# A change to a kernel

A Trainium2 kernel in Tile. Each change is traced through the code before it is run; then its result is given, and at the end why.

## The inputs

From the reference program:

~~~python
D_MODEL = 1024
BATCH = 1
SEQ = 256
DEPTH = 2
N_MIXERS = 2
N_RET_LAYERS = (DEPTH + 1) // 2
N_MLA_LAYERS = DEPTH // 2
MIX_WIDTH = D_MODEL
MEM_LEN = 256
MEM_HEADS = 4
MEM_HEAD_DIM = 64
MEM_WIDTH = MEM_HEADS * MEM_HEAD_DIM
TOK_WIDTH = MIX_WIDTH - MEM_WIDTH
RET_HEADS = 6
RET_DK = 128
RET_DV = TOK_WIDTH // RET_HEADS
RET_CHUNK = 128
RET_IN = 4 * TOK_WIDTH + MEM_WIDTH
MLA_HEADS = 6
MLA_NOPE = 64
MLA_ROPE = 32
MLA_DV = TOK_WIDTH // MLA_HEADS
MLA_Q_RANK = 256
MLA_KV_RANK = 128
MLA_IN = MLA_Q_RANK + MLA_KV_RANK + MLA_ROPE + MEM_WIDTH
MLA_SCALE = (MLA_NOPE + MLA_ROPE) ** -0.5
Q_BLOCK = 128
D_FF = 2816
FFN_RES_WEIGHT = 0.5
ROPE_THETA = 10000.0
NORM_EPS = 1e-6
MIX_WIDTH_2 = D_MODEL
ATTN_HEADS = 8
ATTN_HEAD_DIM = 64
ATTN_DIM = ATTN_HEADS * ATTN_HEAD_DIM
CONV_DIM = D_MODEL // 4
CONV_WIDTH = 3
POOL_WINDOWS = (2, 4, 8, 16)
N_POOL_GROUPS = len(POOL_WINDOWS)
POOL_DIM = D_MODEL // 4
POOL_GD = POOL_DIM // N_POOL_GROUPS
RMS_EPS = 1e-6
def setup_inputs(seed=0):
    out = dict(first_inputs(seed))
    for name, value in second_inputs(seed + 1).items():
        if name != "x":
            out[name + "_2"] = value
    return out
def setup_inputs(seed=0):
    import zlib
    import numpy as np
    out = dict(_drawn_inputs(seed))
    spreads = {}
    factors = {'mem_norm': 6.028,
     'ret_head_norm': 7.554,
     'mla_q_norm': 4.536,
     'mla_kv_norm': 3.075,
     'pool_scale_2': 3.431}
    for name, (base, spread) in spreads.items():
        noise = np.random.default_rng([zlib.crc32(name.encode()), seed]).standard_normal(out[name].shape)
        drawn = base * np.exp(spread * noise) if base else spread * noise
        out[name] = __import__('jax').numpy.asarray(drawn.astype(out[name].dtype))
    for name, factor in factors.items():
        out[name] = (out[name] * factor).astype(out[name].dtype)
    return out
~~~

## The kernel

This version passes the check below. Parts that the changes do not touch are left out, as marked.

~~~python
import math
from contextlib import ExitStack
import concourse.bass as bass
import concourse.tile as tile
from concourse import mybir
from concourse.masks import make_identity
from concourse._compat import with_exitstack
F32 = mybir.dt.float32
F32R = mybir.dt.float32r
BF16 = mybir.dt.bfloat16
I32 = mybir.dt.int32
AF = mybir.ActivationFunctionType
# ... lines 13 to 15 left out
P = 128
D = 1024
KD = 8
S = 256
FF = 2816
NJ = FF // 256
EPS = 1e-6
NEG = -1.0e30
CH = 2048
# ... lines 25 to 31 stand in the diff
M2_ORDER = (3, 2, 0, 1)
@with_exitstack
def tile_kernel(ctx: ExitStack, tc: tile.TileContext, a: dict, out: bass.AP):
    nc = tc.nc
    V, A, G, TE = nc.vector, nc.scalar, nc.gpsimd, nc.tensor
    const = ctx.enter_context(tc.tile_pool(name="const", bufs=1))
    wraw = ctx.enter_context(tc.tile_pool(name="wraw", bufs=RAW))
    wsp = ctx.enter_context(tc.tile_pool(name="wsp", bufs=RING))
    st = ctx.enter_context(tc.tile_pool(name="st", bufs=6))
    txp = ctx.enter_context(tc.tile_pool(name="txp", bufs=2))
    psG = ctx.enter_context(tc.tile_pool(name="psG", bufs=2, space=PSUM))
    psT = ctx.enter_context(tc.tile_pool(name="psT", bufs=2, space=PSUM))
    psA = ctx.enter_context(tc.tile_pool(name="psA", bufs=1, space=PSUM))
    def f32(ap):
        return ap.bitcast(F32)
# ... lines 47 to 49 left out
    def add(key, parts, held=False):
        plan.append((key, parts, held))
    def plan_rows(key, w, lo, n, k0, nk, held=False):
        add(key, [((nk, n), 0, kpn(w)[:, k0:k0 + nk, lo:lo + n])], held)
# ... lines 54 to 56 left out
    def plan_gu(b, l, f, j):
        for hf in range(2):
            ks = slice(4 * hf, 4 * hf + 4)
            cs = slice(256 * j, 256 * j + 256)
# ... lines 61 to 69 left out
    def plan_dn(b, l, f, j, held=False):
# ... lines 71 to 87 left out
    def plan_ret():
        w = a["ret_w_in"][0]
        def blocks(name, lo):
            for hf in range(2):
                plan_rows(("ret", name, 0, hf), w, lo, 512, 4 * hf, 4)
            plan_rows(("ret", name, 1, 0), w, lo + 512, 256, 0, 8)
# ... lines 94 to 96 left out
        plan_rows(("ret", "qm"), w, 3072, 256, 0, 8)
        blocks("v", 1536)
        blocks("g", 2304)
        plan_out("ret_o", a["w_o"][0], RET_ORDER)
    def plan_mla():
        w = a["mla_w_in"][0]
# ... lines 103 to 112 stand in the diff
        for hf in range(2):
            plan_rows(("m2", "v", hf), w, 1024, 512, 4 * hf, 4)
        for name, lo in (("q0", 0), ("k0", 512), ("q1", 256), ("k1", 768),
                         ("p", 2304), ("c", 1792), ("h", 2048), ("b", 1536)):
            plan_rows(("m2", name), w, lo, 256, 0, 8)
# ... lines 118 to 131 left out
    ring, held = [], []
# ... lines 133 to 144 left out
        t = wraw.tile([P, CH], F32, tag="raw", name="raw")
        n = chunk_cols(i)
        for dims, pos, src in plan[i][1]:
# ... lines 148 to 156 left out
    def emit_unit():
# ... lines 158 to 166 left out
            split_t[i] = (where.tile([P, CH], F32R, tag="hi", name="hi", bufs=bufs),
                          where.tile([P, CH], F32R, tag="lo", name="lo", bufs=bufs))
        hi, lo = split_t[i]
# ... lines 170 to 172 left out
        cs = slice(c0, c1)
        A.copy(hi[:, cs], r[:, cs])
        V.tensor_tensor(out=lo[:, cs], in0=r[:, cs], in1=f32(hi[:, cs]), op=ALU.subtract)
# ... lines 176 to 184 left out
    def pump(units):
        cols = 1024 * units
        while cols > 0 and (cur["col"] or may_start()):
            emit_unit()
            cols -= cur["unit"]
    class Chunk:
        def __init__(self, key):
            i = cur["take"]
            assert plan[i][0] == key, (plan[i][0], key)
            cur["take"] += 1
            while cur["split"] <= i:
                assert cur["col"] or may_start(), key
                emit_unit()
            self.i, self.key = i, key
            self.hi, self.lo = split_t.pop(i)
            self.n = self.hi.shape[1]
        def free(self):
            released.add(self.i)
    def tform(po, xh, xl, k, t, ch, kk, cols, start, stop):
        ts = slice(P * t, P * t + P)
        if len(ch.hi.shape) == 4:
            wh = ch.hi[:, kk].rearrange("p s b -> p (s b)")
            wl = ch.lo[:, kk].rearrange("p s b -> p (s b)")
        else:
            wh, wl = ch.hi[:, kk, cols], ch.lo[:, kk, cols]
# ... lines 210 to 221 stand in the diff
        cs = slice(P * m, P * m + P)
        for k in range(KD):
            TE.matmul(po, lhsT=ch.hi[:, k, cs], rhs=xh[:, k, :], start=k == 0, stop=False)
            TE.matmul(po, lhsT=ch.hi[:, k, cs], rhs=xl[:, k, :], start=False, stop=False)
            TE.matmul(po, lhsT=ch.lo[:, k, cs], rhs=xh[:, k, :], start=False, stop=k == KD - 1)
    def out_part(acc, lh, ll, ch, k0, t, start, stop):
        ts = slice(P * t, P * t + P)
        cols = [slice(512 * n, 512 * n + 512) for n in range(2)]
        groups = [(n,) for n in range(2)] if stop else [(0, 1)]
        for ns in groups:
            for kk in range(ch.n):
# ... lines 233 to 237 left out
                for n in ns:
                    TE.matmul(acc[:, n, :], lhsT=lw, rhs=ch.hi[:, kk, cols[n]], start=False, stop=s1)
    def acc_tile(t):
        return psA.tile([P, 2, 512], F32, tag=f"acc{t}", name=f"acc{t}")
    def g_tile():
        return psG.tile([P, 512], F32, tag="g", name="g")
    def t_tile():
        return psT.tile([P, 512], F32, tag="tr", name="tr")
    def transpose(o, i):
        TE.transpose(o, i, ident[0:i.shape[0], 0:i.shape[0]])
    def split_to(hi, lo, src):
# ... lines 249 to 256 stand in the diff
    mhalf = const.tile([P, 8], F32, name="mhalf")
    gT = const.tile([P, KD, 25], F32, name="gT")
    sT = const.tile([P, 2, 16], F32, name="sT")
    cosr = const.tile([P, 2, 64], F32, name="cosr")
    sinr = const.tile([P, 2, 64], F32, name="sinr")
    cosm = const.tile([P, 2, 16], F32, name="cosm")
    sinm = const.tile([P, 2, 16], F32, name="sinm")
# ... lines 264 to 274 stand in the diff
        A.activation(junk, src, AF.Square, scale=1.0 / 32.0, accum_out=ms)
        return rsq(ms, name)
    def tx(t, src, gcol, xh, xl):
        ts = slice(P * t, P * t + P)
        for g in range(2):
            tr = t_tile()
            for i in range(4):
                k = 4 * g + i
                transpose(tr[:, P * i:P * i + P], src[:, P * k:P * k + P])
            tmp = txp.tile([P, 4, P], F32, tag="txtmp", name="txtmp", bufs=2)
            V.tensor_tensor(
                out=tmp, in0=tr.rearrange("p (k n) -> p k n", k=4),
                in1=gT[:, 4 * g:4 * g + 4, gcol:gcol + 1].to_broadcast([P, 4, P]), op=ALU.mult)
            split_to(xh[:, 4 * g:4 * g + 4, ts], xl[:, 4 * g:4 * g + 4, ts], tmp)
    def next_x(gcol):
        def fn(t):
# ... lines 291 to 296 stand in the diff
    def post(t, acc, weight, last=False):
        sc = math.sqrt(1.0 / (D * weight * weight))
        ms = st.tile([P, 2], F32, tag="ms2", name="ms2")
        m1 = st.tile([P, 1], F32, tag="m1", name="m1")
        r = st.tile([P, 1], F32, tag="rpost", name="rpost")
        fg = txp.tile([P, D], F32, tag="fg", name="fg", bufs=2)
        cols = [slice(512 * n, 512 * n + 512) for n in range(2)]
        for n in range(2):
            A.activation(junk[:, cols[n]], acc[:, n, :], AF.Square, scale=sc, accum_out=ms[:, n:n + 1])
            if n == 1:
                V.scalar_tensor_tensor(out=m1, in0=ms[:, 0:1], scalar=EPS / (weight * weight), in1=ms[:, 1:2],
# ... lines 308 to 317 left out
    def turn(src, nk, *dsts):
        n = src.shape[0]
        tr = t_tile()
        for k in range(nk):
            transpose(tr[:, n * k:n * k + n], src[:, P * k:P * k + P])
        tr = tr[:, 0:n * nk].rearrange("p (k r) -> p k r", k=nk)
        for dst, ks, rs in dsts:
# ... lines 325 to 328 left out
        A.dma_start(out=rows[0][0:12, :], in_=a["norm_g_2"].rearrange("l r d -> (l r) d"))
        for r0, n, src in ((CONV, 256, a["conv_w_2"].rearrange("l w c -> (l w) c")), (PSC, 256, a["pool_scale_2"]),
                           (QN, 256, a["mla_q_norm"]), (KVN, 128, a["mla_kv_norm"]),
                           (HN, 128, a["ret_head_norm"].rearrange("o h d -> (o h) d")),
                           (NS, D, a["mem_norm"].rearrange("(o d) -> o d", o=1))):
            A.dma_start(out=rows[1][r0:r0 + src.shape[0], 0:n], in_=src)
    def rest_of_rows():
        turn(rows[0][0:12, :], KD, (gT[:, :, 12:24], slice(0, KD), slice(0, 12)))
        turn(rows[1][0:NS + 1, :], KD, (sT, slice(0, 2), slice(0, NS)), (gT[:, :, 24:25], slice(0, KD), slice(NS, NS + 1)))
    with tc.tile_pool(name="pool0", bufs=1) as pool0:
# ... lines 339 to 341 left out
        A.dma_start(out=row, in_=a["norm_gains"].rearrange("l r d -> (l r) d"))
        emit_dma()
        nc.sync.dma_start(out=xs[1], in_=a["x"][0, P:S, :])
        emit_dma()
        V.memset(warm, 0.0)
# ... lines 347 to 352 stand in the diff
    def rope_tables(pool):
        A.dma_start(out=lgd, in_=a["ret_log_decay"].rearrange("o w h -> (o w h)").partition_broadcast(P))
        posi = pool.tile([P, 2], I32, name="posi", bufs=1)
        for t in range(2):
            A.dma_start(out=posi[:, t:t + 1], in_=a["positions"][0:1, P * t:P * t + P].rearrange("o p -> p o"))
        posf = pool.tile([P, 2], F32, name="posf", bufs=1)
        invf = pool.tile([P, 80], F32, name="invf", bufs=1)
        for i in range(64):
            G.memset(invf[:, i:i + 1], 1.0 / (10000.0 ** (2 * i / 128)))
# ... lines 362 to 369 stand in the diff
            magic = 12582912.0
            V.tensor_scalar(kk_, ang, 1.0 / TWO_PI, None, op0=ALU.mult)
            V.tensor_scalar(kk_, kk_, magic, None, op0=ALU.add)
            V.tensor_scalar(kk_, kk_, magic, None, op0=ALU.subtract)
            rem, parts = TWO_PI, []
            for _ in range(3):
                e = math.floor(math.log2(rem))
                c = math.floor(rem / 2.0 ** (e - 7)) * 2.0 ** (e - 7)
                parts.append(c)
                rem -= c
            parts.append(rem)
# ... lines 381 to 388 left out
            A.activation(sinm, ang[:, :, 64:80], AF.Sin)
            A.activation(cosr, kk_[:, :, 0:64], AF.Sin)
            A.activation(cosm, kk_[:, :, 64:80], AF.Sin)
        return rest
    def ffn(b, l, f, tx1, nxt, last=False, extra=None):
        row = 6 * l + (1 if f == 0 else 5)
        key = (b, l, f)
        with tc.tile_pool(name="ffn", bufs=2) as pool:
            cur["held"] = pool
            held.clear()
            load_pgain(row, b)
# ... lines 400 to 435 stand in the diff
                if j not in dc:
                    dc[j] = Chunk(("dn",) + key + (j,))
                if acc[t] is None:
                    acc[t] = acc_tile(t)
                out_part(acc[t], ah[j], al[j], dc[j], 0, t, j == 0, j == NJ - 1)
                if t == 1:
# ... lines 442 to 465 stand in the diff
                    load_rows()
# ... lines 467 to 481 stand in the diff
            dn(NJ - 3, 1, 0)
            dn(NJ - 2, 1, 0)
            if not last:
                nxt(0)
            dn(NJ - 1, 1, 0)
            post(1, acc[1], 0.5, last)
            cur["held"] = None
    def out_proj(key, mixh, mixl, order, nxt, before=None, fill=None):
        acc = [acc_tile(t) for t in range(2)]
        ch = [Chunk((key, order[0]))]
# ... lines 492 to 502 left out
        for i in range(1, 4):
            if i == 3:
                nxt(0)
                pump(4)
            out_part(acc[1], mixh, mixl, ch[i], 2 * order[i], 1, False, i == 3)
            ch[i].free()
        post(1, acc[1], 1.0)
        pump(4)
    class Memory:
        def __init__(self, l, pool, ep):
# ... lines 513 to 534 stand in the diff
        def kblk(self, m):
            if m == 0:
                self.c = Chunk(("mem", self.l, "k"))
                self.po = g_tile()
            block_s(self.po[:, S * m:S * m + S], self.c, m, self.h, self.lo)
            if m == 1:
                self.c.free()
                A.copy(self.kT, self.po.rearrange("p (m s) -> p m s", m=2))
    class MemAttn:
        def __init__(self, mem, qmT, scale, pool, tag, bufs, mixh, mixl):
            self.mem, self.qmT, self.scale, self.pool, self.tag, self.bufs = mem, qmT, scale, pool, tag, bufs
            self.mix = (mixh, mixl)
            self.p, self.pT = {}, {}
        def s(self, t):
            po = acc_tile(t)
            for pr in range(2):
                for e in range(2):
                    rs = slice(64 * e, 64 * e + 64)
                    TE.matmul(po[:, e, S * pr:S * pr + S], lhsT=self.qmT[rs, pr, P * t:P * t + P],
                              rhs=self.mem.kT[rs, pr, :], start=True, stop=True)
            nm = st.tile([P, 4], F32, tag="nm", name="nm")
            V.tensor_reduce(out=nm, in_=po.rearrange("p e (r s) -> p (e r) s", r=2), axis=AX.X, op=ALU.max)
            sc = self.scale[t]
            sm = st.tile([P, 4], F32, tag="sm", name="sm")
            if sc is None:
                V.tensor_scalar(nm, nm, -0.125, None, op0=ALU.mult)
                sc = 0.125
            else:
                V.tensor_scalar(nm, nm, sc, -1.0, op0=ALU.mult, op1=ALU.mult)
            p = self.pool.tile([P, 4, S], F32, tag=self.tag, name="mp", bufs=self.bufs)
            for h in range(4):
                A.activation(p[:, h, :], po[:, h // 2, S * (h % 2):S * (h % 2) + S], AF.Exp,
                             bias=nm[:, h:h + 1], scale=sc, accum_out=sm[:, h:h + 1])
            V.reciprocal(sm, sm)
            for h in range(4):
                V.tensor_scalar(p[:, h, :], p[:, h, :], sm[:, h:h + 1], None, op0=ALU.mult)
            self.p[t] = p
        def tr(self, t):
            p = self.p.pop(t)
            pT = self.pool.tile([P, 2, 4, P], F32, tag=self.tag, name="mpT", bufs=self.bufs)
            for m in range(2):
                q = t_tile()
                for h in range(4):
                    transpose(q[:, P * h:P * h + P], p[:, h, P * m:P * m + P])
                A.copy(pT[:, m], q.rearrange("p (h n) -> p h n", h=4))
            self.pT[t] = pT
        def o(self, t):
            pT = self.pT.pop(t)
            po = t_tile()
            for h in range(4):
                e, pr = h // 2, h % 2
                for m in range(2):
                    TE.matmul(po[64 * e:64 * e + 64, P * pr:P * pr + P],
                              lhsT=self.mem.v[:, m, P * pr + 64 * e:P * pr + 64 * e + 64],
                              rhs=pT[:, m, h, :], start=m == 0, stop=m == 1)
            ts = slice(P * t, P * t + P)
            split_to(self.mix[0][:, 6:8, ts], self.mix[1][:, 6:8, ts],
                     po[:, 0:2 * P].rearrange("p (k n) -> p k n", k=2))
    def retention(tx1, nxt):
        with tc.tile_pool(name="ret", bufs=1) as pool, ExitStack() as late:
# ... lines 595 to 601 left out
            qmT = pool.tile([P, 2, S], F32, name="qmT")
# ... lines 603 to 605 left out
            ep = early.enter_context(tc.tile_pool(name="ret_e", bufs=1))
            mem = Memory(0, pool, ep)
# ... lines 608 to 623 left out
            chunks, pos = {}, {}
# ... lines 625 to 640 left out
            def ev(name, b, t):
                po = pos.pop((name, b, t))
                nh, h0 = NH[b], H0[b]
                cs = slice(P * h0, P * h0 + P * nh)
                if name in "qk":
# ... lines 646 to 653 left out
                    G.tensor_tensor(out=qr[:, :, 0:64], in0=tcs[:, :, 0:64], in1=tsn[:, :, 64:128], op=ALU.subtract)
                    G.tensor_tensor(out=qr[:, :, 64:128], in0=tcs[:, :, 64:128], in1=tsn[:, :, 0:64], op=ALU.add)
                    def fin():
                        tr = t_tile()
                        for i in range(nh):
                            transpose(tr[:, P * i:P * i + P], qr[:, i, :])
                        dst = qT if name == "q" else kT
                        A.copy(dst[:, h0:h0 + nh, P * t:P * t + P],
                               tr[:, 0:P * nh].rearrange("p (h n) -> p h n", h=nh))
                    rope_q.append(fin)
                elif name == "v":
# ... lines 665 to 674 stand in the diff
            def sct(h):
                po = t_tile()
                for jt in range(2):
                    TE.matmul(po[:, S * jt:S * jt + S], lhsT=kT[:, h, P * jt:P * jt + P], rhs=qT[:, h, :],
                              start=True, stop=True)
                w = lp.tile([P, 2, S], F32, tag="sc", name="sc", bufs=6)
                d = dec.pop(h).rearrange("p b n -> p (b n)")
# ... lines 682 to 709 left out
            def ttok(t):
                for g in range(2):
                    tr = t_tile()
# ... lines 713 to 758 left out
            lp = late.enter_context(tc.tile_pool(name="ret_l", bufs=1))
            vt = [lp.tile([P, 768], F32, name=f"vt{t}") for t in range(2)]
            gs = [lp.tile([P, 768], F32, name=f"gs{t}") for t in range(2)]
# ... lines 762 to 773 left out
            ma = MemAttn(mem, qmT, rs8, pool, W4, NW4, None, None)
# ... lines 775 to 788 left out
            ma.tr(1)
            sct(4)
            sct(5)
            mixhl = pool.tile([P, 2, KD, S], F32R, tag="big", name="mixhl")
            mixh, mixl = mixhl[:, 0], mixhl[:, 1]
            mx["h"], mx["l"] = mixh, mixl
            ma.mix = (mixh, mixl)
            blk("g", 0, 0)
            ma.o(0)
            blk("g", 1, 0)
# ... lines 799 to 809 stand in the diff
            load_pgain(9, 0)
            early = ExitStack()
            qmT = pool.tile([P, 2, S], F32, name="qmT")
            qkT = pool.tile([P, 12, S], F32, name="qkT")
            qT, kT = qkT[0:96, 0:6], qkT[0:96, 6:12]
# ... lines 815 to 829 stand in the diff
            def cev(t):
                c = ep.tile([P, 416], F32, tag="c", name="c", bufs=2)
                A.activation(c, gps.pop("c"), AF.Copy, scale=rinv[t][:, 0:1])
                cs_[t] = c
                ms = st.tile([P, 2], F32, tag="msc", name="msc")
                A.activation(junk[:, 0:256], c[:, 0:256], AF.Square, scale=1.0 / 16.0, accum_out=ms[:, 0:1])
                A.activation(junk[:, 256:384], c[:, 256:384], AF.Square, scale=P ** -0.5, accum_out=ms[:, 1:2])
                r = rsq(ms, "rc")
# ... lines 838 to 848 left out
            def tcq(t):
                ts = slice(P * t, P * t + P)
                tr = t_tile()
# ... lines 852 to 859 left out
            def tqm(t):
                tr = t_tile()
# ... lines 862 to 865 left out
            def up(t):
# ... lines 867 to 878 left out
                for n in range(3):
                    o = akv[:, n, 0:384] if n < 2 else gkv[:, 0:384]
                    w = cu[1]
                    cs = slice(384 * n, 384 * n + 384)
# ... lines 883 to 922 left out
            def tqk(t):
                for src, dst in ((qf[t], qT), (kf[t], kT)):
                    for g in range(2):
                        tr = t_tile()
# ... lines 927 to 959 left out
            def so(t, hp):
                x = pT.pop((t, hp))
                po = t_tile()
                for e in range(2):
                    for m in range(2):
                        TE.matmul(po[:, P * e:P * e + P], lhsT=vt[m][:, 2 * hp + e, :], rhs=x[:, e, m, :],
                                  start=m == 0, stop=m == 1)
                ts = slice(P * t, P * t + P)
                split_to(mixh[:, 2 * hp:2 * hp + 2, ts], mixl[:, 2 * hp:2 * hp + 2, ts],
                         po[:, 0:2 * P].rearrange("p (k n) -> p k n", k=2))
            mem.load(0)
            mem.load(1)
            cmm(0)
            tx1()
# ... lines 974 to 982 stand in the diff
            qmblk(1)
# ... lines 984 to 1022 stand in the diff
            ch = {}
            def o_(i, t):
                c = MLA_ORDER[i]
                if i not in ch:
                    ch[i] = Chunk(("mla_o", c))
                out_part(acc[t], mixh, mixl, ch[i], 2 * c, t, i == 0, i == 3)
                if t == 1:
                    ch[i].free()
# ... lines 1031 to 1047 left out
            pump(3)
            o_(3, 1)
            post(1, acc[1], 1.0)
            pump(4)
    def mixer2(l, tx1, nxt):
        with tc.tile_pool(name="mix2", bufs=1) as pool:
            load_pgain(6 * l + 3, 1)
            qT = pool.tile([P, 4, S], F32, name="qT")
            kT = pool.tile([P, 4, S], F32, name="kT")
# ... lines 1057 to 1076 stand in the diff
                    G.affine_select(out=msk[:, c0:c0 + P], in_=msk[:, c0:c0 + P], compare_op=ALU.is_gt, fill=NEG,
                                    base=0, pattern=[[1, P]], channel_multiplier=-1)
                G.memset(bd, 0.0)
                for buf in (pad, s_a, s_b):
# ... lines 1081 to 1094 stand in the diff
                if not vc:
                    vc.extend(Chunk(("m2", "v", hf)) for hf in range(2))
                po = g_tile()
                block_t(po, t, vc)
                if t == 1:
                    for c in vc:
                        c.free()
                return po
            def vev(t, po):
                A.activation(vt[t], po, AF.Copy, scale=rinv[t][:, 0:1])
            def q0blk(t):
                if not qc:
                    qc.append(Chunk(("m2", "q0")))
                po = g_tile()[:, 0:256]
                block_t(po, t, qc)
                if t == 1:
                    qc[0].free()
                qsb[t] = pool.tile([P, 256], F32, tag="z", name="q0", bufs=3)
                V.tensor_scalar(qsb[t], po, rinv[t][:, 0:1], None, op0=ALU.mult)
            def tq0():
                tr = t_tile()
                for m in range(2):
# ... lines 1117 to 1130 stand in the diff
                c = Chunk(("m2", name))
                po = g_tile()
                for m in range(2):
                    block_s(po[:, S * m:S * m + S], c, m, xTh, xTl)
                c.free()
                return po.rearrange("p (m s) -> p m s", m=2)
            def scaled(name, dst, r=None):
                V.tensor_tensor(out=dst, in0=sblk(name), in1=bcn(rb if r is None else r), op=ALU.mult)
            zs, ls = {}, {}
            def zstep(i):
                po = acc_tile(i % 2)
                for e in range(2):
                    rs = slice(64 * e, 64 * e + 64)
                    TE.matmul(po[:, e, 0:256], lhsT=kT[rs, i, 0:P], rhs=qT[rs, i, :], start=True, stop=True)
                for e in range(2):
                    rs = slice(64 * e, 64 * e + 64)
# ... lines 1147 to 1168 stand in the diff
                z = zs.pop(i)
                po = t_tile()[:, 0:S]
                for e in range(2):
                    o = po[64 * e:64 * e + 64, :]
                    hs = slice(128 * i + 64 * e, 128 * i + 64 * e + 64)
# ... lines 1174 to 1179 stand in the diff
                G.tensor_tensor(out=s_b[:, 1, 2:f], in0=s_a[:, 1, 2:f], in1=s_a[:, 1, 0:f - 2], op=ALU.add)
                G.tensor_tensor(out=s_b[hi_, 0, 2:f], in0=s_a[hi_, 0, 2:f], in1=s_a[hi_, 0, 0:f - 2], op=ALU.add)
                G.tensor_copy(s_a[hi_, 0, :], s_b[hi_, 0, :])
                G.tensor_tensor(out=s_a[:, 1, 4:f], in0=s_b[:, 1, 4:f], in1=s_b[:, 1, 0:f - 4], op=ALU.add)
                G.tensor_tensor(out=s_b[hi_, 1, 8:f], in0=s_a[hi_, 1, 8:f], in1=s_a[hi_, 1, 0:f - 8], op=ALU.add)
                G.tensor_copy(s_a[hi_, 1, 16:f], s_b[hi_, 1, 16:f])
                G.tensor_tensor(out=s_a[:, :, 16:f], in0=s_a[:, :, 16:f], in1=rcnt, op=ALU.mult)
                G.tensor_tensor(out=s_a[:, :, 16:f], in0=s_a[:, :, 16:f], in1=pad[:, :, 16:f], op=ALU.subtract)
            def pool_maps():
                po = t_tile()
                for m in range(2):
                    TE.matmul(po[:, S * m:S * m + S], lhsT=bd[:, m, :], rhs=s_a[:, m, 16:f], start=True, stop=True)
                for m in range(2):
                    ps = sT[:, m, PSC + l:PSC + l + 1]
                    A.activation(mixh[:, 6 + m, :], po[:, S * m:S * m + S], AF.Copy, scale=ps)
                    V.scalar_tensor_tensor(out=mixl[:, 6 + m, :], in0=po[:, S * m:S * m + S], scalar=ps,
                                           in1=f32(mixh[:, 6 + m, :]), op0=ALU.mult, op1=ALU.subtract)
# ... lines 1197 to 1213 stand in the diff
            zstep(1)
# ... lines 1215 to 1237 stand in the diff
            for m in range(2):
                V.tensor_scalar(y[:, m, :], u[:, m, :], sT[:, m, cw + 2:cw + 3], None, op0=ALU.mult)
                for d in (1, 2):
                    V.scalar_tensor_tensor(out=y[:, m, d:S], in0=u[:, m, 0:S - d],
                                           scalar=sT[:, m, cw + 2 - d:cw + 3 - d], in1=y[:, m, d:S],
                                           op0=ALU.mult, op1=ALU.add)
            G.tensor_tensor(out=y, in0=y, in1=bcn(rb), op=ALU.mult)
# ... lines 1245 to 1247 left out
            split_to(mixh[:, 4:6, :], mixl[:, 4:6, :], u)
# ... lines 1249 to 1254 left out
    ffn(0, 0, 0, second(next_x(0)), n_, extra=rope_tables)
# ... lines 1256 to 1297 left out
~~~

## The check

Each version is built for the chip and then run in the instruction-level simulator with its race detector on. The run must end, and the outputs must be finite and agree with the reference within bounds. A version can fail by a data race, a semaphore race, a deadlock, NaN or inf, wrong values, a read of memory that it has not written, or a refusal by the build. The simulator fills memory that was never written with NaN and refuses most reads of bytes that still belong to an earlier tile. Tile gives a tile its slot at its first write; tiles of one tag take their slots in the order in which the code first writes them, while other ready work may be reordered; a deadlock over slots is found when the kernel is built.

## Change 1, to the kernel above

~~~diff
--- before.py
+++ after.py
@@ -25,7 +25,7 @@
 RING = 4
 RAW = 3
 HELD = 3
-UNIT = 1024
+NA = 3
 TWO_PI = 2.0 * math.pi
 RET_ORDER = (3, 0, 1, 2)
 MLA_ORDER = (3, 0, 1, 2)
@@ -103,10 +103,10 @@
         for hf in range(2):
             plan_rows(("mla", "c", hf), w, 0, 416, 4 * hf, 4)
         plan_rows(("mla", "qm"), w, 416, 256, 0, 8)
-        plan_rows(("mem", 1, "v"), a["mem_w_kv"][1], 256, 256, 0, 8)
+        plan_rows(("mem", 1, "k"), a["mem_w_kv"][1], 0, 256, 0, 8)
         plan_rows(("mla", "uq"), a["mla_w_uq"][0], 0, 576, 0, 2)
         plan_rows(("mla", "ukv"), a["mla_w_ukv"][0], 0, 1152, 0, 1)
-        plan_rows(("mem", 1, "k"), a["mem_w_kv"][1], 0, 256, 0, 8)
+        plan_rows(("mem", 1, "v"), a["mem_w_kv"][1], 256, 256, 0, 8)
         plan_out("mla_o", a["w_o"][1], MLA_ORDER)
     def plan_mix2(l):
         w = a["w_in_2"][l]
@@ -210,12 +210,14 @@
         TE.matmul(po, lhsT=xh[:, k, ts], rhs=wh, start=start, stop=False)
         TE.matmul(po, lhsT=xh[:, k, ts], rhs=wl, start=False, stop=False)
         TE.matmul(po, lhsT=xl[:, k, ts], rhs=wh, start=False, stop=stop)
-    def block_t(po, t, chunks, cols=slice(None), xh=None, xl=None):
+    def block_t(po, t, chunks, cols=slice(None), xh=None, xl=None, mid=None, at=3):
         xh, xl = (xTh, xTl) if xh is None else (xh, xl)
         n = sum(c.n for c in chunks)
         k = 0
         for c in chunks:
             for kk in range(c.n):
+                if mid and k == at:
+                    mid()
                 tform(po, xh, xl, k, t, c, kk, cols, k == 0, k == n - 1)
                 k += 1
     def block_s(po, ch, m, xh, xl):
@@ -249,8 +251,9 @@
         A.copy(hi, src)
         V.tensor_tensor(out=lo, in0=src, in1=f32(hi), op=ALU.subtract)
     xs = [const.tile([P, D], F32, name=f"x{t}") for t in range(2)]
-    xTh = const.tile([P, KD, S], F32R, name="xTh")
-    xTl = const.tile([P, KD, S], F32R, name="xTl")
+    xT = const.tile([P, KD, 2, S], F32R, name="xT")
+    xTh, xTl = xT[:, :, 0, :], xT[:, :, 1, :]
+    ones = const.tile([P, P], F32R, name="ones")
     junk = const.tile([P, D], BF16, name="junk")
     ident = const.tile([P, P], F32, name="ident")
     pgain = const.tile([P, D], F32, name="pgain")
@@ -264,11 +267,12 @@
     lgd = const.tile([P, 12], F32, name="lgd")
     CONV, PSC, QN, KVN, HN = 0, 6, 8, 9, 10
     rinv = [None, None]
+    rsq_at = [None]
     def rsq(ms, name):
         n = ms.shape[1]
         r = st.tile([P, 8], F32, tag="rsq", name=name, bufs=8)
         V.tensor_scalar(ms, ms, EPS, None, op0=ALU.add)
-        G.tensor_tensor(out=r[:, 0:n], in0=ms, in1=mhalf[:, 0:n], op=ALU.pow)
+        rsq_at[0] = G.tensor_tensor(out=r[:, 0:n], in0=ms, in1=mhalf[:, 0:n], op=ALU.pow)
         return r
     def x_stats(src, name="rinv"):
         ms = st.tile([P, 1], F32, tag="ms", name="ms")
@@ -291,6 +295,15 @@
             tx(t, xs[t], gcol, xTh, xTl)
             rinv[t] = x_stats(xs[t])
         return fn
+    def token_norms(pool):
+        po = t_tile()
+        rb = pool.tile([P, S], F32, tag="rb", name="rb", bufs=1)
+        for t in range(2):
+            dg = pool.tile([P, P], F32, tag="dg", name="dg", bufs=1)
+            V.tensor_scalar(dg, ident, rinv[t][:, 0:1], None, op0=ALU.mult)
+            TE.matmul(po[:, P * t:P * t + P], lhsT=f32(ones), rhs=dg, start=True, stop=True)
+        A.copy(rb, po[:, 0:S])
+        return rb
     def load_pgain(row, b):
         src = a["norm_gains" if b == 0 else "norm_g_2"].rearrange("l r d -> (l r) d")
         nc.sync.dma_start(out=pgain, in_=src[row, :].partition_broadcast(P))
@@ -347,6 +360,7 @@
         A.activation(warm, warm, AF.Silu)
         make_identity(nc, ident)
         G.memset(mhalf, -0.5)
+        G.memset(f32(ones), 1.0)
         with tc.high_priority():
             turn(row, KD, (gT[:, :, 0:12], slice(0, KD), slice(0, 12)))
             next_x(0)(0)
@@ -362,8 +376,8 @@
         for i in range(16):
             G.memset(invf[:, 64 + i:65 + i], 1.0 / (10000.0 ** (2 * i / 32)))
         def rest():
-            ang = pool.tile([P, 2, 80], F32, tag="sg", name="ang")
-            kk_ = pool.tile([P, 2, 80], F32, tag="sg", name="kk_")
+            ang = pool.tile([P, 2, 80], F32, tag="g", name="ang")
+            kk_ = pool.tile([P, 2, 80], F32, tag="g", name="kk_")
             V.tensor_copy(posf, posi)
             for t in range(2):
                 V.tensor_scalar(ang[:, t, :], invf, posf[:, t:t + 1], None, op0=ALU.mult)
@@ -400,36 +414,67 @@
             ah, al, av = {}, {}, {}
             gc, gp = {}, {}
             more = extra(pool) if extra else None
-            def gu_mm(j, t):
+            def gu_mm(j, t, mid=None):
                 if j not in gc:
                     gc[j] = [Chunk(("gu",) + key + (j, hf)) for hf in range(2)]
                 gp[j, t] = g_tile()
-                block_t(gp[j, t], t, gc[j])
+                block_t(gp[j, t], t, gc[j], mid=mid)
                 if t == 1:
                     for c in gc.pop(j):
                         c.free()
             def gu_ev(j, t):
                 po = gp.pop((j, t))
-                sg = pool.tile([P, 256], F32, tag="sg", name="sg")
+                if t == 0:
+                    av[j] = pool.tile([P, 2, S], F32, tag="v", name="av")
+                sg = pool.tile([P, 256], F32, tag="g", name="sg")
                 A.activation(sg, po[:, 0:256], AF.Silu, scale=rinv[t][:, 0:1])
-                v = pool.tile([P, 256], F32, tag="av", name="av", bufs=5)
-                V.scalar_tensor_tensor(out=v, in0=po[:, 256:512], scalar=rinv[t][:, 0:1], in1=sg,
+                V.scalar_tensor_tensor(out=av[j][:, t], in0=po[:, 256:512], scalar=rinv[t][:, 0:1], in1=sg,
                                        op0=ALU.mult, op1=ALU.mult)
-                av[j, t] = v
             def gu(j, t, units=3):
                 gu_mm(j, t)
                 gu_ev(j, t)
                 pump(units)
+            def parts(j, src):
+                ah[j] = pool.tile([P, 2, S], F32R, tag="ah", name="ah", bufs=NA)
+                al[j] = pool.tile([P, 2, S], F32R, tag="al", name="al", bufs=NA)
+                split_to(ah[j], al[j], src)
             def tr(j):
-                ah[j] = pool.tile([P, 2, S], F32R, tag="ah", name="ah", bufs=4)
-                al[j] = pool.tile([P, 2, S], F32R, tag="al", name="al", bufs=4)
+                v = av.pop(j)
                 p = t_tile()
                 for kk in range(2):
                     for t in range(2):
-                        transpose(p[:, S * kk + P * t:S * kk + P * t + P],
-                                  av[j, t][:, P * kk:P * kk + P])
-                split_to(ah[j], al[j], p.rearrange("p (k s) -> p k s", k=2))
-                del av[j, 0], av[j, 1]
+                        transpose(p[:, S * kk + P * t:S * kk + P * t + P], v[:, t, P * kk:P * kk + P])
+                parts(j, p.rearrange("p (k s) -> p k s", k=2))
+            def block(j, s, m):
+                po = (g_tile if s == 0 else t_tile)()
+                cs = slice(P * m, P * m + P)
+                for k in range(KD):
+                    c, kk = gc[j][k // 4], k % 4
+                    TE.matmul(po, lhsT=c.hi[:, kk, s, cs], rhs=xT[:, k].rearrange("p a n -> p (a n)"),
+                              start=k == 0, stop=False)
+                    TE.matmul(po[:, 0:S], lhsT=c.lo[:, kk, s, cs], rhs=xTh[:, k, :], start=False, stop=k == KD - 1)
+                return po
+            def gs(j, units=2):
+                gc[j] = [Chunk(("gu",) + key + (j, hf)) for hf in range(2)]
+                g = pool.tile([P, 2, S], F32, tag="g", name="g")
+                v = pool.tile([P, 2, S], F32, tag="v", name="v")
+                for m in range(2):
+                    po = block(j, 0, m)
+                    A.copy(g[:, m], po[:, S:2 * S])
+                    V.tensor_tensor(out=g[:, m], in0=po[:, 0:S], in1=g[:, m], op=ALU.add)
+                    V.tensor_tensor(out=g[:, m], in0=g[:, m], in1=rb, op=ALU.mult)
+                    A.activation(g[:, m], g[:, m], AF.Silu)
+                    G.tensor_tensor(out=g[:, m], in0=g[:, m], in1=rb, op=ALU.mult)
+                    pump(units)
+                    po = block(j, 1, m)
+                    A.copy(v[:, m], po[:, S:2 * S])
+                    V.tensor_tensor(out=v[:, m], in0=po[:, 0:S], in1=v[:, m], op=ALU.add)
+                    V.tensor_tensor(out=v[:, m], in0=v[:, m], in1=g[:, m], op=ALU.mult)
+                    if m == 1:
+                        for c in gc.pop(j):
+                            c.free()
+                    pump(units)
+                parts(j, v)
             acc = [None, None]
             dc = {}
             def dn(j, t, units=2):
@@ -442,24 +487,21 @@
                     dc.pop(j).free()
                 pump(units)
             gu_mm(0, 0)
-            if tx1:
-                tx1()
             gu_ev(0, 0)
-            gu(1, 0, 0)
+            gu_mm(1, 0, tx1)
+            gu_ev(1, 0)
             cur["unit"] = 1024
             gu(0, 1)
             gu(1, 1)
-            gu(2, 0)
+            rb = token_norms(pool)
             tr(0)
             tr(1)
-            gu(2, 1)
+            gs(2)
             for j in range(2):
                 dn(j, 0)
                 dn(j, 1)
             for j in range(3, NJ - 2):
-                gu(j, 0)
-                tr(j - 1)
-                gu(j, 1)
+                gs(j)
                 dn(j - 1, 0)
                 dn(j - 1, 1)
                 if more and j == 3:
@@ -467,15 +509,10 @@
                 if more and j == 4:
                     more()
                     rest_of_rows()
-            gu(NJ - 2, 0)
-            tr(NJ - 3)
-            gu(NJ - 2, 1)
+            gs(NJ - 2)
             cur["unit"] = 512
-            gu(NJ - 1, 0)
-            tr(NJ - 2)
-            gu(NJ - 1, 1, 4)
+            gs(NJ - 1)
             dn(NJ - 3, 0, 2)
-            tr(NJ - 1)
             dn(NJ - 2, 0, 2)
             dn(NJ - 1, 0, 0)
             post(0, acc[0], 0.5, last)
@@ -513,22 +550,22 @@
             self.l, self.ep = l, ep
             self.kT = pool.tile([P, 2, S], F32, name="mkT")
             self.v = pool.tile([P, 2, S], F32, name="mv")
-            self.h = ep.tile([P, KD, S], F32R, name="memTh")
-            self.lo = ep.tile([P, KD, S], F32R, name="memTl")
+            self.h = ep.tile([P, KD, S], F32R, tag="mixh", name="memTh")
+            self.lo = ep.tile([P, KD, S], F32R, tag="mixl", name="memTl")
             self.m = [None, None]
         def load(self, t):
             self.m[t] = txp.tile([P, D], F32, tag="fg", name="mem", bufs=2)
-            A.dma_start(out=self.m[t], in_=a["mem"][0, P * t:P * t + P, :])
+            (nc.sync if self.l == 0 else A).dma_start(out=self.m[t], in_=a["mem"][0, P * t:P * t + P, :])
         def norm(self, t):
             r = x_stats(self.m[t], "rmem")
             V.tensor_scalar(self.m[t], self.m[t], r[:, 0:1], None, op0=ALU.mult)
         def tx(self, t):
             tx(t, self.m[t], 24, self.h, self.lo)
-        def vblk(self, t):
+        def vblk(self, t, mid=None):
             if t == 0:
                 self.c = Chunk(("mem", self.l, "v"))
                 self.po = g_tile()
-            block_t(self.po[:, S * t:S * t + S], t, [self.c], xh=self.h, xl=self.lo)
+            block_t(self.po[:, S * t:S * t + S], t, [self.c], xh=self.h, xl=self.lo, mid=mid, at=6)
             if t == 1:
                 self.c.free()
                 A.copy(self.v, self.po.rearrange("p (m s) -> p m s", m=2))
@@ -665,10 +702,10 @@
                     A.activation(vt[t][:, cs], po, AF.Copy, scale=rinv[t][:, 0:1])
                 else:
                     A.activation(gs[t][:, cs], po, AF.Silu, scale=rinv[t][:, 0:1])
-            def blk(name, b, t):
+            def blk(name, b, t, units=4):
                 mm(name, b, t)
                 ev(name, b, t)
-                pump(4)
+                pump(units)
             def fin1():
                 rope_q.pop(0)()
             sc_ = {}
@@ -799,11 +836,13 @@
             yv(0)
             ma.o(1)
             ln(0)
-            blk("g", 0, 1)
+            blk("g", 0, 1, 0)
             yv(1)
-            blk("g", 1, 1)
+            blk("g", 1, 1, 0)
             ttok(0)
+            pump(2)
             ln(1)
+            pump(2)
             out_proj("ret_o", mixh, mixl, RET_ORDER, nxt, lambda t: t == 1 and ttok(1))
     def mla(tx1, nxt):
         with tc.tile_pool(name="mla", bufs=1) as pool, ExitStack() as late:
@@ -815,15 +854,15 @@
             vt = [pool.tile([P, 6, P], F32, name=f"vt{t}") for t in range(2)]
             ep = early.enter_context(tc.tile_pool(name="mla_e", bufs=1))
             cT = ep.tile([P, 2, 3, S], F32R, name="cT")
-            mem = Memory(1, pool, ep)
+            mem = Memory(1, pool, pool)
             cqm, cc, cu = [], [], []
             cs_, rq, rkv, qms = [None] * 2, [None] * 2, [None] * 2, [None] * 2
             gps = {}
-            def cmm(t):
+            def cmm(t, mid=None):
                 if not cc:
                     cc.extend(Chunk(("mla", "c", hf)) for hf in range(2))
                 gps["c"] = g_tile()[:, 0:416]
-                block_t(gps["c"], t, cc)
+                block_t(gps["c"], t, cc, mid=mid, at=6)
                 if t == 1:
                     for c in cc:
                         c.free()
@@ -974,9 +1013,8 @@
             cev(0)
             qmblk(0)
             mem.norm(0)
-            mem.tx(0)
             key_rope(0)
-            cmm(1)
+            cmm(1, lambda: mem.tx(0))
             cev(1)
             tcq(0)
             mem.norm(1)
@@ -984,39 +1022,40 @@
             key_rope(1)
             tqm(0)
             mem.tx(1)
-            mem.vblk(0)
             tcq(1)
+            mem.kblk(0)
             up(0)
-            mem.vblk(1)
             tqm(1)
             pump(4)
-            mem.kblk(0)
+            mem.kblk(1)
             up(1)
             tqk(0)
-            mem.kblk(1)
             pump(4)
             tqk(1)
             early.close()
             lp = late.enter_context(tc.tile_pool(name="mla_l", bufs=1))
-            mixh = lp.tile([P, KD, S], F32R, name="mixh")
-            mixl = lp.tile([P, KD, S], F32R, name="mixl")
-            ma = MemAttn(mem, qmT, [None, None], lp, "m4", 3, mixh, mixl)
+            ma = MemAttn(mem, qmT, [None, None], lp, "m4", 4, None, None)
             ma.s(0)
             s_(0, 0)
+            ma.s(1)
+            mem.vblk(0)
             s_(0, 1)
-            ma.s(1)
             ma.tr(0)
+            mixh = pool.tile([P, KD, S], F32R, tag="mixh", name="mixh")
+            mixl = pool.tile([P, KD, S], F32R, tag="mixl", name="mixl")
+            ma.mix = (mixh, mixl)
+            mem.vblk(1)
             st_(0, 0)
             s_(0, 2)
+            ma.tr(1)
+            ma.o(0)
             so(0, 0)
-            ma.o(0)
             st_(0, 1)
             s_(1, 0)
-            ma.tr(1)
+            ma.o(1)
             so(0, 1)
             st_(0, 2)
             s_(1, 1)
-            ma.o(1)
             so(0, 2)
             pump(4)
             acc = [acc_tile(t) for t in range(2)]
@@ -1057,20 +1096,17 @@
             vt = [pool.tile([P, 512], F32, name=f"vt{t}") for t in range(2)]
             mixh = pool.tile([P, KD, S], F32R, name="mixh")
             mixl = pool.tile([P, KD, S], F32R, name="mixl")
-            tri = pool.tile([P, P], F32, name="tri")
-            ones = pool.tile([P, P], F32, name="ones")
+            tri = pool.tile([P, P], F32R, name="tri")
             msk = pool.tile([P, 384], F32, name="msk")
             rcnt = pool.tile([P, 2, S], F32, name="rcnt")
             bd = pool.tile([P, 2, P], F32, name="bd")
             pad = pool.tile([P, 2, 16 + S], F32, name="pad")
             s_a = pool.tile([P, 2, 16 + S], F32, name="s_a")
             s_b = pool.tile([P, 2, 16 + S], F32, name="s_b")
-            rb = pool.tile([P, S], F32, name="rb")
             rb2 = pool.tile([P, S], F32, name="rb2")
             f = 16 + S
             def fixed():
-                G.memset(ones, 1.0)
-                G.affine_select(out=tri, in_=ones, compare_op=ALU.is_ge, fill=0.0, base=0,
+                G.affine_select(out=tri, in_=f32(ones), compare_op=ALU.is_ge, fill=0.0, base=0,
                                 pattern=[[-1, P]], channel_multiplier=1)
                 G.memset(msk, 0.0)
                 for c0 in (0, 256):
@@ -1081,14 +1117,12 @@
                     G.memset(buf[:, :, 0:16], 0.0)
                 for g in range(4):
                     rs = slice(64 * (g % 2), 64 * (g % 2) + 64)
-                    G.iota(rcnt[rs, g // 2, :], [[1, S]], base=1, channel_multiplier=0,
+                    G.memset(rcnt[rs, g // 2, 16:S], 0.5 ** (g + 1))
+                    G.iota(rcnt[rs, g // 2, 0:16], [[1, 16]], base=1, channel_multiplier=0,
                            allow_small_or_imprecise_dtypes=True)
-                    A.dma_start(out=bd[rs, g // 2, rs], in_=a["pool_w_2"][l, g])
-            def counts():
-                for g in range(4):
-                    rs = slice(64 * (g % 2), 64 * (g % 2) + 64)
-                    V.tensor_scalar(rcnt[rs, g // 2, :], rcnt[rs, g // 2, :], float(2 ** (g + 1)), None, op0=ALU.min)
-                V.reciprocal(rcnt, rcnt)
+                    G.tensor_scalar(rcnt[rs, g // 2, 0:16], rcnt[rs, g // 2, 0:16], float(2 ** (g + 1)), None,
+                                    op0=ALU.min)
+                    nc.sync.dma_start(out=bd[rs, g // 2, rs], in_=a["pool_w_2"][l, g])
             vc, qc = [], []
             qsb = [None, None]
             def vblk(t):
@@ -1117,14 +1151,6 @@
                     for t in range(2):
                         transpose(tr[:, S * m + P * t:S * m + P * t + P], qsb[t][:, P * m:P * m + P])
                 A.copy(qT[:, 0:2], tr.rearrange("p (m s) -> p m s", m=2))
-            def norms():
-                po = t_tile()
-                for t in range(2):
-                    dg = pool.tile([P, P], F32, tag="dg", name="dg", bufs=1)
-                    V.tensor_scalar(dg, ident, rinv[t][:, 0:1], None, op0=ALU.mult)
-                    TE.matmul(po[:, P * t:P * t + P], lhsT=ones, rhs=dg, start=True, stop=True)
-                A.copy(rb, po[:, 0:S])
-                G.tensor_tensor(out=rb2, in0=rb, in1=rb, op=ALU.mult)
             def bcn(r):
                 return r.unsqueeze(1).to_broadcast([P, 2, S])
             def sblk(name):
@@ -1147,22 +1173,29 @@
                     TE.matmul(po[:, e, 256:384], lhsT=kT[rs, i, P:2 * P], rhs=qT[rs, i, P:2 * P],
                               start=True, stop=True)
                 z = pool.tile([P, 2, 384], F32, tag="z", name="z", bufs=3)
-                w = pool.tile([P, 2, 384], F32, tag="w", name="w", bufs=3)
+                w = pool.tile([P, 2, 384], F32, tag="w", name="w", bufs=2)
                 V.scalar_tensor_tensor(out=z, in0=po[:, :, 0:384], scalar=0.125,
                                        in1=msk.unsqueeze(1).to_broadcast([P, 2, 384]), op0=ALU.mult, op1=ALU.add)
                 V.scalar_tensor_tensor(out=w, in0=z, scalar=-1.0, in1=z, op0=ALU.mult, op1=ALU.min)
                 A.activation(w, w, AF.Exp)
                 A.activation(w, w, AF.Ln, bias=1.0)
-                V.scalar_tensor_tensor(out=w, in0=z, scalar=0.0, in1=w, op0=ALU.max, op1=ALU.add)
                 zs[i], ls[i] = z, w
             def cstep(i):
                 z, w = zs.pop(i), ls.pop(i)
-                for e in range(2):
-                    po = t_tile()
-                    TE.matmul(po[:, 0:256], lhsT=tri, rhs=w[:, e, 0:256], start=True, stop=False)
-                    TE.matmul(po[:, 128:256], lhsT=ones, rhs=w[:, e, 256:384], start=False, stop=True)
-                    TE.matmul(po[:, 256:384], lhsT=tri, rhs=w[:, e, 256:384], start=True, stop=True)
-                    V.tensor_tensor(out=z[:, e, :], in0=z[:, e, :], in1=po[:, 0:384], op=ALU.subtract)
+                V.scalar_tensor_tensor(out=w, in0=z, scalar=0.0, in1=w, op0=ALU.max, op1=ALU.add)
+                wp = [pool.tile([P, 2, 384], F32R, tag=f"w{j}", name="wp", bufs=2 - j) for j in range(2)]
+                split_to(wp[0], wp[1], w)
+                ac = acc_tile(i % 2)
+                p0 = ac[:, 0, :].rearrange("p (e n) -> p e n", e=2)
+                p1 = ac[:, 1, 0:256].rearrange("p (e n) -> p e n", e=2)
+                for j in range(2):
+                    TE.matmul(p0, lhsT=tri, rhs=wp[j][:, :, 0:256], start=j == 0, stop=False)
+                for j in range(2):
+                    TE.matmul(p0[:, :, 128:256], lhsT=ones, rhs=wp[j][:, :, 256:384], start=False, stop=j == 1)
+                for j in range(2):
+                    TE.matmul(p1, lhsT=tri, rhs=wp[j][:, :, 256:384], start=j == 0, stop=j == 1)
+                V.tensor_tensor(out=z[:, :, 0:256], in0=z[:, :, 0:256], in1=p0, op=ALU.subtract)
+                V.tensor_tensor(out=z[:, :, 256:384], in0=z[:, :, 256:384], in1=p1, op=ALU.subtract)
                 A.activation(z, z, AF.Exp)
                 zs[i] = z
             def ostep(i):
@@ -1174,6 +1207,8 @@
                     TE.matmul(o, lhsT=vt[0][:, hs], rhs=z[:, e, 0:256], start=True, stop=False)
                     TE.matmul(o[:, P:S], lhsT=vt[1][:, hs], rhs=z[:, e, 256:384], start=False, stop=True)
                 split_to(mixh[:, i, :], mixl[:, i, :], po)
+            def counts():
+                V.reciprocal(rcnt[:, :, 0:16], rcnt[:, :, 0:16])
             def windows():
                 hi_ = slice(64, 128)
                 G.tensor_tensor(out=s_a[:, :, 1:f], in0=pad[:, :, 1:f], in1=pad[:, :, 0:f - 1], op=ALU.add)
@@ -1197,17 +1232,19 @@
             v0 = vblk(0)
             tx1()
             vev(0, v0)
-            fixed()
+            with tc.issue_after(rsq_at[0].ins):
+                fixed()
             q0blk(0)
             vev(1, vblk(1))
             pump(3)
             q0blk(1)
-            counts()
-            norms()
+            rb = token_norms(pool)
+            G.tensor_tensor(out=rb2, in0=rb, in1=rb, op=ALU.mult)
             pump(3)
             scaled("k0", kT[:, 0:2])
             tq0()
             pump(4)
+            tc.keep_in_program_order(A.preload_act_table_set("natural_log_exp_and_others"))
             zstep(0)
             scaled("q1", qT[:, 2:4])
             pump(4)
@@ -1215,23 +1252,24 @@
             scaled("k1", kT[:, 2:4])
             cstep(0)
             pump(4)
-            zstep(2)
+            counts()
             scaled("p", pad[:, :, 16:])
             windows()
+            zstep(2)
+            ostep(0)
             cstep(1)
-            ostep(0)
             pump(4)
-            zstep(3)
             gc = pool.tile([P, 2, S], F32, name="gc")
             scaled("c", gc, rb2)
+            zstep(3)
+            ostep(1)
             cstep(2)
-            ostep(1)
             pump(4)
             u = pool.tile([P, 2, S], F32, name="u")
             hv = sblk("h")
             V.tensor_tensor(out=u, in0=hv, in1=gc, op=ALU.mult)
+            ostep(2)
             cstep(3)
-            ostep(2)
             pump(4)
             y = gc
             cw = CONV + 3 * l
~~~

### Trace

1. The hunks in order.
 - Constants: `UNIT` goes, `NA = 3` comes.
 - MLA plan: the memory k and v chunks swap places.
 - `block_t` gains `mid`/`at`.
 - `xTh`/`xTl` become views of one `xT` [P,8,2,256] F32R, and `ones` is a const F32R tile.
 - `rsq_at` keeps the last pow instruction, and `token_norms` builds `rb` in tags rb and dg.
 - `ones` is memset through `f32`, and the rope tiles move to tag g.
 - FFN: new `gs`/`block`; tags g and v (2 slots each), `ah`/`al` (3 slots).
 - `Memory`: tags mixh/mixl, a DMA queue choice, and `mid` in `vblk`.
 - Retention: pump counts only.
 - MLA: memory transposes inside `cmm`, `kblk` early, `vblk` late, `m4` with 4 slots, mix tiles reusing the memory slots.
 - mixer2: `tri` F32R, new `rcnt` filling, `cstep` with split operands in acc banks, `issue_after`, table preload, new step order.

2. `UNIT`. No printed line reads it; `emit_unit` and its setup are left out, so an unseen use stays open. The printed code reads `cur["unit"]`.

3. `xT`. `xTh[:, k, ts]` is a unit-step run within a 2048-byte row pair. `xT[:, k].rearrange("p a n -> p (a n)")` is 512 contiguous F32R elements, the moving limit. Output `po` [P,512] F32 is exactly one 2 KiB bank.

4. `block` by hand. At k=0, `start=True` over all 512 columns gives Whi·xh in 0:256 and Whi·xl in 256:512. Then `po[:, 0:S]` adds Wlo·xh. At k=7 only the left half gets `stop`. Does the unstopped right half matter? The Trainium skill's PSUM page says the last-matmul flag has no observable effect on hardware, and hardware allows a synchronised read in the middle of a group. Only one start per bank occurs in the group, so no bits are cleared midway. The sum of both halves has the same three products as `tform`. Closed for hardware.

5. `gs` arithmetic. Chunk `hi` is 4-D (kk, s, b), since `tform` flattens "p s b". `gu_ev` takes 0:256 as gate, so s=0 is the gate and s=1 the up part. `gc[j][k // 4], k % 4` walks two chunks of four. g = silu(raw·rb)·rb, v = raw_up·g, equal to the old (up·r)·silu(gate·r). Partition is the FF row in block m, column the token. That matches `tr`, which writes block kk at `S * kk + P * t`. GpSimd touches only `g` and `rb`, both SBUF.

6. `rb`. `dg` is diag(rinv), so ones.T·dg gives rinv[token] on every partition. `rinv[1]` comes from `tx1`, called at k=3 of `gu_mm(1, 0, tx1)`, before `token_norms`. That block reads tokens 0:128 while `tx1` writes 128:256. Its transposes go to psT banks, not the open g bank, so they cannot clear its bits. `ones` is written in the prologue under the same const tile. `dg` with one slot waits for the first matmul, which depends on nothing later.

7. FFN slots, NJ=11. v: av[0] and av[1] hold both; `tr(0)`, `tr(1)` read them before `gs(2)` writes the third. ah: 0, 1, 2 fill three slots; dn 0 and 1 run before gs(3); gs(4) follows dn(2). After the loop dn has reached 7; gs(9) reuses 6's slot and gs(10) reuses 7's, leaving 8, 9, 10 live, exactly 3. g: `ang` and `kk_` take both slots at j=4 and are released before gs(5) needs one; lines 381 to 388 are left out. Chunk order is gu0, gu1, gu2, dn0, dn1, gu3, dn2 and so on to gu9, gu10, dn8, as before.

8. FFN space falls: 2+5+16 = 23 KiB of these tags becomes 4+4+12+1.5 = 21.5 KiB, with 0.5 KiB more in const.

9. MLA chunk order. The code takes c, qm, k (`kblk(0)`), uq and ukv (`up(0)`), v (`vblk(0)`), then mla_o; the new plan has exactly this. k, uq and ukv make 3 held of RING 4. `kblk` reads all 256 memory tokens; `mem.tx(0)` in `cmm(1)` and `mem.tx(1)` both stand before it, and `mem.norm(0)` precedes `cmm(1)`. One g bank is held across `up(0)`, as `vblk` held one before.

10. Mix tiles over memory tiles, one slot each. `mixh = pool.tile(... tag="mixh")` stands before `mem.vblk(1)`, which still reads `self.h`. Is that a read of stolen bytes or a circular wait? The slot is given at first write, and that is `ma.o(0)`'s `split_to`, after `vblk(1)`. No wait runs back. `ma.mix` is set before it. `mem.v` is copied at `vblk(1)`, before `ma.o(0)`. m4 carries p0, p1, pT0, pT1: four at most, four slots. `s_` is left out; between `vblk(0)` and `vblk(1)` one g bank stays free for it.

11. MLA space: for the mix tiles and `m4` the late phase was pool + 28 KiB, now pool + 16 + 16, plus 0.5 in const: growth 4.5 KiB in the late phase. Too many tiles are left out to form the total.

12. mixer2 space in bytes.
 - const: 8192+16384+512+2048+512+4096+32+800+128+1280+64 = 34048.
 - wraw 24576, wsp 65536, txp 12288: running 136448. st is about 2500.
 - mixer2: q/k/v 12288, mix 16384, tri 512, msk 1536, rcnt 2048, bd 1024, three pads 6528, rb/rb2/dg 2560, z 9216, w 6144, w0 6144, w1 3072, gc and u 4096: 71552.
 - Total about 210500 against about 212,800. It fits.

13. `cstep`. p0 is bank 0 of the acc tile as [2,256]; p1 is 256 columns of bank 1. p0: tri·hi with start, tri·lo, then ones·hi/lo onto 128:256 of each e. p1 has its own start in another bank. This equals the old three products per e. Moving N is 512, 256, 256. tri and ones hold 0 and 1, exact in any rounding, and hi+lo keeps w's precision. Each V subtract has one PSUM input.

14. `ones` is written as F32 (`G.memset(f32(ones), 1.0)`) and read as F32R. Might a build rule demand an F32R writer? The Trainium skill does not say. The value has no bits to round, so the number is right; whether a builder check exists stays open.

15. mixer2 rotation. z: q0 tiles are gone after `tq0`; z0, z1, z2 are live before `ostep(0)`, three slots; z3 follows `ostep(0)`. w: w2 is written after `cstep(0)` read w0, w3 after `cstep(1)`. acc: z0:0, z1:1, c0:0, z2:0, c1:1, z3:1, c2:0, c3:1, each after its predecessor's readers. Each `ostep(i)` follows `cstep(i)`. The max(z,0) add moved to `cstep` before the split; z is unchanged between.

16. `rcnt`: 16:256 gets 0.5^(g+1) = 1/2, 1/4, 1/8, 1/16. 0:16 gets min(1..16, window), then `counts()` takes the reciprocal before `windows()`. All 256 columns are written. `bd` is memset before its DMA. `rb` is bound before the first `scaled`.

17. `issue_after(rsq_at[0].ins)`: that pow belongs to `tx1`, traced earlier and independent of `fixed`, so no cycle. The preload names a set with both Exp and Ln; its builder call is not described, and later Copy activations are in every set.

18. Weighing. Slots, banks, chunk order and algebra close. The riskiest new access is the mix tile over `mem.h`, closed by the first write falling in `ma.o(0)` after `mem.vblk(1)`. Open remain, among others, the MLA space and the F32-written F32R `ones`, both build matters and neither shown to fail. The forecast is a pass.

Verdict before the run: it passes the check (chance of passing: 75 in 100).

### Result

The version passed the check.

## Why change 1 passed

A near version deadlocked:

~~~text
DeadlockException: Deadlock detected!
Tile v_467 (needed by I-515, InstTensorCopy from kernel.py::470) is waiting for a slot of tag 'v' (without tag= or offset=, a tile's tag is its name) of pool 'ffn' (bufs=2); all of that tag's slots are held by av_294, av_371.
Tile tr_573 (needed by I-574, InstMatmult from kernel.py::249) is waiting for a slot of tag 'tr' (without tag= or offset=, a tile's tag is its name) of pool 'psT' (bufs=2); all of that tag's slots are held by tr_498, tr_540.
[cut]
~~~

From that version to this one:

~~~diff
--- before.py
+++ after.py
@@ -495,7 +495,7 @@
             gu(1, 1)
             rb = token_norms(pool)
-            gs(2)
             tr(0)
             tr(1)
+            gs(2)
             for j in range(2):
                 dn(j, 0)
~~~

The tightest place is the hand-over in `ffn` from `gu` to `gs`. Tag `v` has two slots, and `av[0]` and `av[1]` fill both. Each is freed only after the transposes of its `tr(j)` have read it. `gs(2)` writes a third `v` tile. Here `tr(0)` and `tr(1)` stand before `gs(2)`, so the releases it needs depend on nothing that it holds.

The near version put `gs(2)` first. Its message names `v_467` waiting on `av_294` and `av_371`, and `tr_573` waiting on `tr_498` and `tr_540`. The holders of `tr` are likely the two `block(2, 1, m)` outputs, since `block` takes `t_tile` for s=1. They are released only once `A.copy(v[:, m], po[:, S:2 * S])` and the add have read them, and that copy needs the `v` slot. The transposes that would free `av` come later in the same tag order and need a `tr` slot. That closes the cycle. The deciding rule is that slots of a tag are given at first write, in code order. It is the checker's stated rule, and the message confirms it.

In the later loop each `gs(j)` ends with `parts(j, v)`, which reads `v` before the next `gs`, so only the hand-over needed the order.

On a chip. No chip run of this version is shown, and a pass in the simulator leaves that open.

The trace in hindsight. The forecast was right. Step 7 decided it: "`tr(0)`, `tr(1)` read them before `gs(2)` writes the third". It counted the `v` slots but not the `tr` slots that complete the near version's cycle. The pass settles two doubts for the check: the MLA space of step 11 and the F32-written F32R `ones` of step 14. It also settles the preload call of step 17. Steps 9 and 10 rested partly on left-out lines of `up` and `s_`, step 7 on those of `rest`, and the total of step 12 on tiles not printed; step 11 gave only a growth and formed no total.

To carry over. When a new stage shares a two-slot SBUF tag and a two-slot PSUM tag with the stage it replaces, check at the hand-over that the old tiles' last readers, and the PSUM slots those readers need, come before the new stage's first writes.
